# A change to a kernel

A Trainium2 kernel in Tile. Each change is traced through the code before it is run; then its result is given, and at the end why.

## The inputs

From the reference program:

~~~python
D_MODEL = 1024
BATCH = 1
SEQ = 1024
DEPTH = 1
CTX_LEN = 256
GRID_W = 64
D_CONV = 1024
CONV_W = 3
N_HEADS = 8
DK = 64
DV = 128
D_MLSTM = N_HEADS * DV
D_FF = 4 * D_MODEL
CHUNK = 128
N_DIR = 2
N_BRANCH = 2
EPS = 1e-6
STATE_SPLITS = (N_HEADS * DK, D_MLSTM, N_DIR * N_HEADS, N_DIR * N_HEADS)
REST_SPLITS = (N_HEADS * DK, D_MLSTM, D_CONV, D_CONV, D_CONV, N_BRANCH * D_MODEL)
COL_SPLITS = STATE_SPLITS + REST_SPLITS
D_IN = sum(COL_SPLITS)
N_STATE_COLS = sum(STATE_SPLITS)
COL_OFFSETS = tuple(np.cumsum(COL_SPLITS)[:-1].tolist())
STATE_OFFSETS = tuple(np.cumsum(STATE_SPLITS)[:-1].tolist())
F_GATE_OFFSET = N_HEADS * DK + D_MLSTM + N_DIR * N_HEADS
kernel_name = "hybrid_conv_mlstm_prefix_dit"
_drawn_inputs = setup_inputs
def setup_inputs(seed: int = 0) -> dict:
    key = jax.random.key(seed)
    ks = jax.random.split(key, 20)
    def nrm(k, shape, s):
        return jax.random.normal(k, shape, jnp.float32) * s
    b_in = nrm(ks[7], (DEPTH, D_IN), 0.02)
    b_in = b_in.at[:, F_GATE_OFFSET:F_GATE_OFFSET + N_DIR * N_HEADS].add(
        jnp.tile(jnp.linspace(3.0, 6.0, N_HEADS), N_DIR))
    return {
        "x": nrm(ks[0], (BATCH, SEQ, D_MODEL), 1.0),
        "c": nrm(ks[1], (BATCH, D_MODEL), 1.0),
        "ctx": nrm(ks[2], (BATCH, CTX_LEN, D_MODEL), 1.0),
        "c_ctx": nrm(ks[3], (D_MODEL,), 1.0),
        "w_mod": nrm(ks[4], (DEPTH, D_MODEL, 6 * D_MODEL), 0.5 * D_MODEL ** -0.5),
        "b_mod": nrm(ks[5], (DEPTH, 6 * D_MODEL), 0.02),
        "norm1_w": 1.0 + nrm(ks[6], (DEPTH, D_MODEL), 0.02),
        "w_in": nrm(ks[8], (DEPTH, D_MODEL, D_IN), D_MODEL ** -0.5),
        "b_in": b_in,
        "conv_w": nrm(ks[9], (DEPTH, CONV_W, D_CONV), 0.5),
        "mlstm_norm_w": 1.0 + nrm(ks[10], (DEPTH, D_MLSTM), 0.02),
        "w_conv_out": nrm(ks[11], (DEPTH, D_CONV, D_MODEL), D_CONV ** -0.5),
        "w_mlstm_out": nrm(ks[12], (DEPTH, D_MLSTM, D_MODEL), D_MLSTM ** -0.5),
        "w_out": nrm(ks[13], (DEPTH, D_MODEL, D_MODEL), D_MODEL ** -0.5),
        "norm2_w": 1.0 + nrm(ks[14], (DEPTH, D_MODEL), 0.02),
        "w_ff1": nrm(ks[15], (DEPTH, D_MODEL, D_FF), D_MODEL ** -0.5),
        "w_ff2": nrm(ks[16], (DEPTH, D_FF, D_MODEL), D_FF ** -0.5),
        "final_norm_w": 1.0 + nrm(ks[17], (D_MODEL,), 0.02),
    }
def setup_inputs(seed=0):
    import zlib
    import numpy as np
    out = dict(_drawn_inputs(seed))
    spreads = {}
    factors = {'ctx': 24.792,
     'c_ctx': 27.344,
     'norm1_w': 6.798,
     'mlstm_norm_w': 64.0,
     'norm2_w': 48.784,
     'final_norm_w': 8.045,
     'w_mlstm_out': 3.082}
    for name, (base, spread) in spreads.items():
        noise = np.random.default_rng([zlib.crc32(name.encode()), seed]).standard_normal(out[name].shape)
        drawn = base * np.exp(spread * noise) if base else spread * noise
        out[name] = __import__('jax').numpy.asarray(drawn.astype(out[name].dtype))
    for name, factor in factors.items():
        out[name] = (out[name] * factor).astype(out[name].dtype)
    return out
~~~

## The kernel

This version passes the check below. Parts that the changes do not touch are left out, as marked.

~~~python
from contextlib import ExitStack
import concourse.bass as bass
import concourse.tile as tile
from concourse import mybir
from concourse._compat import with_exitstack
F32 = mybir.dt.float32
F32R = mybir.dt.float32r
AF = mybir.ActivationFunctionType
ALU = mybir.AluOpType
PSUM = bass.MemoryType.PSUM
P = 128
D = 1024
KT = 8
T = 1024
TT = 8
NCTX = 2
H = 8
NF = 32
EPS = 1e-6
NPG = 37
NPG2 = 4
PUMP = 1300.0
F32N = (1, 2, 3, 4, 5, 8)
LO_G = (1, 4, 5, 6, 9, 11, 12, 15)
ORDER = (
    "x0 m0 x2 h0 m1 x3 o1 h3 o0 x1 n3 m2 m3 m4 h2 n2 o3 h1 r0 n1 o4 o2 y0 n0 r1 y1 c0 m6 f0 m5 m7 m9 o5 o6 f1 u0 r2 m8 y2 c1 "
    "f2 u1 o9 w0 o7 j1 c2 r3 o8 y3 u2 r4 m10 w1 z0 y4 c3 j0 m11 o11 f3 f4 j2 f5 f6 z1 c4 u3 g0 m12 m13 o10 m15 u4 g1 o13 r5 "
    "g2 y5 j4 m14 c5 o12 x7 o15 u5 r6 h7 o14 j3 r7 y6 c6 v0 y7 v1 x4 h4 u6 b0 j5 f7 x6 g3 c7 u7 n7 v2 x5 h6 j7 j6 g4 g5 h5 b1 "
    "g6 g7 x9 b2 x8 e0 n4 t1 n6 n5 f10 u10 f11 f12 t2 j10 u11 s1 f13 f14 t0 u14 u12 j12 s2 f15 h8 f16 u15 n8 g10 f17 j11 t3 "
    "u13 h9 j15 C0 s0 u17 n9 g11 u16 j13 g12 j14 f20 f21 g13 f22 f23 j17 s3 u20 j16 t5 g14 u21 g15 f24 s5 f25 f26 u25 u22 t4 "
# ... lines 31 to 37 stand in the diff
COLS = {}
_off = 0
for _name, _n in (("unit_b", NUNIT), ("n1", 8), ("n2", 8), ("mn", 8), ("cw", 24), ("bmod", 48), ("c2", 16)):
    COLS[_name] = (_off, _n)
    _off += _n
NCOL = _off
CST = {}
_off = 0
for _name, _n in (("ident", 128), ("mask", 256), ("ones", 128), ("ident2", 128), ("flip", 128), ("dsel", 128), ("t2", 64), ("tri", 256), ("e", 8), ("sel", 16), ("selt", 128), ("selc", 16), ("selct", 32), ("ec", 2), ("comb", 2)):
    if _name == "ident2":
        NCST0 = _off
    CST[_name] = (_off, _n)
    _off += _n
NCST = _off
@with_exitstack
def tile_block(ctx: ExitStack, tc: tile.TileContext, x, cx, w_mod1, w_mod, w_v0, w_v, w_unit, w_conv, w_mls, w_o, w_f1, w_f2, cols_d, rows_d, cst_d, out):
    nc = tc.nc
    pinned = [False]
    class Engine:
        def __init__(self, e):
            self.e = e
# ... lines 59 to 66 left out
    V, A, G, PE, SY = Engine(nc.vector), Engine(nc.scalar), Engine(nc.gpsimd), Engine(nc.tensor), nc.sync
    cpool = ctx.enter_context(tc.tile_pool(name="cpool", bufs=1))
    dpool = ctx.enter_context(tc.tile_pool(name="dpool", bufs=1, space=bass.MemoryType.DRAM))
    pg = ctx.enter_context(tc.tile_pool(name="pg", bufs=NPG))
    ws = ctx.enter_context(tc.tile_pool(name="ws", bufs=2))
    def dma(dst, src, pin=True):
        i = SY.dma_start(dst, src)
        if pin:
            tc.keep_in_program_order(i)
    uid = [0]
    def nm(s):
        uid[0] += 1
        return f"{s}_{uid[0]}"
    def page(shape, dt=F32, name="pg"):
        return pg.tile(shape, dt, tag="pg", name=nm(name))
    def half(name):
        return ws.tile([P, 512], F32, tag="half", name=nm(name), bufs=4)
# ... lines 84 to 94 left out
    ident, flip = C("ident"), C("flip")
    mask = C("mask").rearrange("p (d t) -> p d t", d=2)
    def split(src, hi, lo, eng_hi=None, eng_lo=None, pin=False):
        p, pinned[0] = pinned[0], pinned[0] or pin
        V.tensor_copy(hi, src) if eng_hi is V else A.activation(hi, src, AF.Copy)
        (eng_lo or G).tensor_tensor(lo, src, hi.bitcast(F32), op=ALU.subtract)
        pinned[0] = p
    def load_w_now(src, eng_lo=None, eng_hi=None):
        n = 1024
        st = ws.tile([P, n], F32, tag="wst", name=nm("wst"))
        dma(st, src, pin=False)
        hi = ws.tile([P, n], F32R, tag="whi", name=nm("whi"))
        lo = ws.tile([P, n], F32R, tag="wlo", name=nm("wlo"))
        split(st, hi, lo, eng_hi, eng_lo)
        return hi, lo
    stream, ready = [], []
    def fetch(n=1):
        while stream and len(ready) < n:
            ready.append(load_w_now(*stream.pop(0)))
    def take():
        fetch(1)
        w = ready.pop(0)
        fetch(1)
        return w
# ... lines 119 to 132 left out
    def keep(f):
        def call(*a, **kw):
            p, pinned[0] = pinned[0], True
            f(*a, **kw)
            pinned[0] = p
        return call
# ... lines 139 to 147 left out
    def bank(tag="g"):
        if tag == "g":
            pool = psg
            if psg2:
                pool = (psg, psg2[0])[turn[0] % 8 > 2]
                turn[0] += 1
            return pool.tile([P, 512], F32, tag="g", name=nm("psg"))
        return psm.tile([P, 512], F32, tag=tag, name=nm("ps" + tag), bufs=2 if tag == "o" else 1)
# ... lines 156 to 169 left out
    def wide(st, eng_hi=None, eng_lo=None):
        hi, lo = page([P, 1024], F32R, "whi"), page([P, 1024], F32R, "wlo")
        split(st, hi, lo, eng_hi, eng_lo, pin=True)
        return hi, lo
    def load_wide(src, **kw):
        st = page([P, 1024], name="wst")
        dma(st, src)
        return wide(st, **kw)
    def load_wide_s(src, **kw):
        st = ws.tile([P, 1024], F32, tag="wst", name=nm("wst"))
        dma(st, src)
        return wide(st, **kw)
    dma(cst0, cst_d[:, :NCST0])
    def rstd_of(xt, scratch):
        ss = ws.tile([P, 1], F32, tag="ss", name=nm("ss"))
        keep(A.activation)(scratch, xt, AF.Square, accum_out=ss)
        sd = ws.tile([P, 1], F32, tag="sd", name=nm("sd"))
        A.activation(sd, ss, AF.Sqrt, bias=eps_c, scale=1.0 / D)
        rs = ws.tile([P, 1], F32, tag="rs", name=nm("rs"))
        V.reciprocal(rs, sd)
        return rs
    def transposed(tiles, k):
        b = bank(("m0", "o", "m1", "o")[k % 4])
        for j, t in enumerate(tiles):
            PE.transpose(b[:, j * P : (j + 1) * P], xs[t][:, k * P : (k + 1) * P], ident)
        return b[:, : len(tiles) * P]
    comb = ws.tile([4, 2], F32, tag="comb", name="comb", bufs=1)
    dma(comb, cst_d[0:4, CST["comb"][0] : CST["comb"][0] + 2])
    mcol = bank("u")
# ... lines 199 to 201 left out
    def mod_load(n):
        w = page([P, 1024], name="wmod")
        dma(w, w_mod1[n // 2, n % 2])
        if n in F32N:
            return [(sil4, w)]
        hi, lo = [page([P, 1024], F32R, t_) if n % 2 else ws.tile([P, 1024], F32R, tag=t_, name=nm(t_)) for t_ in ("whi", "wlo")]
        A.activation(hi, w, AF.Copy)
        lows["o", n] = lambda: (G if n in LO_G else V).tensor_tensor(lo, w, hi.bitcast(F32), op=ALU.subtract)
        return [(silr, hi), (silr, lo)]
    def mod_rows(k):
        b = bank("o")[0:4, 0:256]
        for n in (2 * k, 2 * k + 1):
            ops = loads.pop(n)
            for j in range(4):
                for i, (a, w_) in enumerate(ops):
                    PE.matmul(b, a[:, 4 * (n % 2) + j, :], w_[:, j * 256 : j * 256 + 256], start=n % 2 == 0 and j == 0 and i == 0, stop=n % 2 == 1 and j == 3 and i == len(ops) - 1)
        return b
    def mod_cols(k, r):
        for s_ in range(2):
            PE.matmul(mcol[:, 4 * k + 2 * s_ : 4 * k + 2 * s_ + 2], r[:, s_ * P : (s_ + 1) * P], comb, start=True, stop=True)
        V.tensor_tensor(mod1[:, :, :, k], mcol[:, 4 * k : 4 * k + 4].rearrange("p (s v) -> p v s", s=2), bmod1[:, :, k][:, None, :].to_broadcast([P, 2, 2]), op=ALU.add)
        V.tensor_scalar(mod1[:, :, 1, k], mod1[:, :, 1, k], 1.0, col("n1", k), op0=ALU.add, op1=ALU.mult)
    hh_ = [page([P, T], F32R, "hh") for _ in range(KT)]
    hl_ = [page([P, T], F32R, "hl") for _ in range(KT)]
    def modulate(src, hi, sh, sc, i, keep=None):
        tmp = keep if keep is not None else half("mtmp")[:, : src.free_size()]
        if i % 2 and keep is None:
            A.activation(tmp, src, AF.Identity, bias=sh, scale=sc)
        else:
            V.tensor_scalar(tmp, src, sc, sh, op0=ALU.mult, op1=ALU.add)
        if hi is not None:
            A.activation(hi, tmp, AF.Copy)
        return tmp
    def modulate_split(src, hi, lo, sh, sc, i, keep=None):
        tmp = modulate(src, hi, sh, sc, i, keep)
        if hi is not None:
            (G if i % 2 else V).tensor_tensor(lo, tmp, hi.bitcast(F32), op=ALU.subtract)
    def cs_(k):
        return slice((k % 4) * 256, (k % 4) * 256 + 256)
    PASS = ((0, 0), (0, 1), (1, 0))
    def gemm_unit(w, act, rate=1.0):
        o = [bank(), bank()]
        for hf in range(2):
            for k in range(KT):
                for i, (a, b) in enumerate(PASS):
                    PE.matmul(o[hf], w[a][:, k * P : (k + 1) * P], act[b][k][:, hf * 512 : hf * 512 + 512], start=k == 0 and i == 0, stop=k == KT - 1 and i == 2)
                pump(650 * rate)
        return o
    hT = (hh_, hl_)
    def gemm_k(w, act, hf, o, k):
        for i, (a, b) in enumerate(PASS):
            for w_, o_ in zip(w, o):
                PE.matmul(o_, w_[a][:, k * P : (k + 1) * P], act[b][k][:, hf * 512 : hf * 512 + 512], start=k == 0 and i == 0, stop=k == KT - 1 and i == 2)
    def gemm_half(w, act, hf, o):
        for k in range(KT):
            gemm_k(w, act, hf, o, k)
    kb8 = cpool.tile([P, 4], F32, name="kb8")
    V.tensor_scalar(kb8, col("unit_b", U_K, 4), 0.125, None, op0=ALU.mult)
    def evac_k(p, kT, o, hf):
        A.activation(kT[:, hf * 512 : hf * 512 + 512], o, AF.Identity, bias=kb8[:, p : p + 1], scale=0.125)
    def evac_q(p, q2, o, hf):
        for hh in range(2):
            for dd in range(2):
                A.activation(
                    q2[hf][dd * 64 : dd * 64 + 64, hh, :], o[hh * 64 : hh * 64 + 64, :],
                    AF.Identity, bias=col("unit_b", U_Q + p)[hh * 64 : hh * 64 + 64, :],
                )
    for p in range(1, 4):
        stream += [(w_v[p - 1, :, 0:1024],), (w_v[p - 1, :, 1024:2048], V), (w_unit[U_K + p],), (w_unit[U_Q + p],)]
    stream += [(w_unit[U_O + h],) for h in range(H)]
    for n in range(KT):
        stream += [(w_unit[U_MB + n],), (w_mls[n],)]
    for j in range(KT):
        stream += [(w_unit[U_X + j],), (w_unit[U_GC + j],), (w_unit[U_GB + j],)]
    for n in range(KT):
# ... lines 277 to 283 stand in the diff
    def v_out(p):
        vb = wm.tile([P, 256], F32, tag="vb", name=nm("vb"), bufs=1)
        dma(vb, rows_d[0:1, p * 256 : p * 256 + 256].to_broadcast([P, 256]), pin=p == 0)
        va = [page([P, 2, 4, 129], name="va") for _ in range(2)]
        vc = wm.tile([P, 2, 2, 129], F32, tag="vc", name=nm("vc"), bufs=1)
        for t_ in (*va, vc):
            G.memset(t_[:, :, :, 128:129], 1.0)
        return va, vc, vb
    def load_v0(i):
        kn = min(3, KT - 3 * i)
        st = ws.tile([P, 1024], F32, tag="wst", name=nm("v0s"))[:, :864].rearrange("p (k n) -> p k n", n=288)
        dma(st[:, :kn, :], w_v0[:, 3 * i : 3 * i + kn, :])
        hi, lo = [ws.tile([P, 3, 288], F32R, tag=t_, name=nm(t_)) if i < 2 else page([P, 3, 288], F32R, t_) for t_ in ("whi", "wlo")]
        A.activation(hi[:, :kn, :], st[:, :kn, :], AF.Copy)
        lows["b", i] = lambda: V.tensor_tensor(lo[:, :kn, :], st[:, :kn, :], hi[:, :kn, :].bitcast(F32), op=ALU.subtract)
        return [(hi[:, k, :], lo[:, k, :]) for k in range(kn)]
    def begin_v(p):
        wts = []
        fetch(2)
        for _ in range(2):
            hi, lo = [w.rearrange("p (k n) -> p k n", n=256) for w in ready.pop(0)]
            wts += [(hi[:, k, :], lo[:, k, :]) for k in range(4)]
            fetch(1)
        return *v_out(p), wts, 256
    def chunk_v(p, c, vs):
        _, _, _, wts, n = vs
        o = bank()
        for k in range(KT):
# ... lines 312 to 316 left out
            for i, (a, b) in enumerate(((0, 0), (0, 1), (1, 0))):
                PE.matmul(o[:, :n], acts[a], wts[k][b], start=k == 0 and i == 0, stop=k == KT - 1 and i == 2)
# ... lines 319 to 321 left out
    def chunk_out(p, c, vs, o):
        va, vc, vb, _, _ = vs
        dst = va[c // 4][:, :, c % 4, 0:128] if c < 8 else vc[:, :, c - 8, 0:128]
        V.tensor_tensor(dst, o[:, 0:256].rearrange("p (h v) -> p h v", h=2), vb.rearrange("p (h v) -> p h v", h=2), op=ALU.add)
        if p == 0:
            for i in range(2):
                gd_ = (gz[:, i, 0:128].rearrange("p (d c h) -> p d c h", d=2, c=8)[:, :, c] if c < 8 else gz[:, i, 128:160].rearrange("p (d c h) -> p d c h", d=2, c=2)[:, :, c - 8])
                s_ = slice(i * 16, i * 16 + 16)
                V.tensor_tensor(gd_, o[:, 256 + i * 16 : 272 + i * 16].rearrange("p (d h) -> p d h", d=2), gb[:, s_].rearrange("p (d h) -> p d h", d=2), op=ALU.add)
    def proj_v(p):
        vs = begin_v(p)
        for c in (8, 9, 0, 1, 2, 3, 4, 5, 6, 7):
            chunk_out(p, c, vs, chunk_v(p, c, vs))
            if c == 5:
                fetch(1)
        return vs[:2]
    def proj_k(p):
        w = take() if p else wkq[0]
        kT = page([P, T], name="kT") if p else kT0
        if p:
            o = gemm_unit(w, hT)
            for hf in range(2):
                evac_k(p, kT, o[hf], hf)
        kcT = half("kcT")[:, 0:256]
        o = bank()
        for k in range(KT):
            for i, (a, b) in enumerate(PASS):
                PE.matmul(o[:, :256], w[a][:, k * P : (k + 1) * P], (hch, hcl)[b][k // 4][:, cs_(k)], start=k == 0 and i == 0, stop=k == KT - 1 and i == 2)
        pump(2600)
        A.activation(kcT, o[:, :256], AF.Identity, bias=kb8[:, p : p + 1], scale=0.125)
        return kT, kcT
    def proj_q(p):
        q2 = [page([P, 2, 512], name="q2") for _ in range(2)]
        o = gemm_unit(take(), hT)
        for hf in range(2):
            evac_q(p, q2, o[hf], hf)
        return q2
    gt = {n_: cpool.tile([P, 160 if n_ == "a" else 128], F32, name="gt_" + n_) for n_ in ("a", "wk", "gd")}
    ga = gt["a"]
    gv = {n_: t_[:, 0:128].rearrange("p (d c h) -> p d c h", d=2, c=8) for n_, t_ in gt.items()}
# ... lines 362 to 364 left out
    nmd = dpool.tile([2, P, P], F32, name="nmd")
    nmv = nmd.rearrange("i (d c h) t -> i d c h t", d=2, c=8)
    def gates():
# ... lines 368 to 379 left out
        A.activation(u, u, AF.Exp, scale=-1.0)
        V.tensor_scalar(v, u, 1.0, None, op0=ALU.add)
        V.tensor_scalar(r, v, -1.0, None, op0=ALU.add)
        V.tensor_tensor(r, u, r, op=ALU.subtract)
        V.reciprocal(rc, v)
        V.tensor_tensor(r, r, rc, op=ALU.mult)
        A.activation(v, v, AF.Ln)
        V.tensor_tensor(r, r, v, op=ALU.add)
        V.scalar_tensor_tensor(lf, f, 0.0, r, op0=ALU.min, op1=ALU.subtract)
# ... lines 389 to 417 left out
        at = small(128)
        for d in range(2):
            rows = slice(d * 64, d * 64 + 64)
# ... lines 421 to 441 left out
        V.tensor_reduce(mpr, sel, axis=mybir.AxisListType.X, op=ALU.add)
# ... lines 443 to 445 left out
        V.tensor_scalar(dg2, ident, ne, None, op0=ALU.mult)
        A.activation(dec, mpr, AF.Exp, bias=ne)
# ... lines 448 to 454 left out
        ts, td, nmr = small(128), small(64), small(256).rearrange("p (i t) -> p i t", i=2)
# ... lines 456 to 475 left out
    for t_ in wqz:
        G.memset(t_, 0.0)
    def mlstm(p, va, vc, kT, kcT, q2):
# ... lines 479 to 500 left out
        us = [page([P, 2, 4, 129], name="us") for _ in range(2)]
# ... lines 502 to 574 left out
        A.activation(ssq, ssq, AF.Sqrt, bias=eps_c, scale=1.0 / 128)
# ... lines 576 to 595 left out
    def feat(g, k):
        v, sl = (0, slice(g * 512, g * 512 + 512)) if g < 2 else (1, cs_(k))
        hi, lo = (hh_[k], hl_[k]) if g < 2 else (hch[k // 4], hcl[k // 4])
# ... lines 599 to 602 left out
    def square(t):
        xh = page([P, D], name="xh")
        ss = ws.tile([P, 1], F32, tag="ss", name=nm("ss"))
        A.activation(xh, xs[t], AF.Square, accum_out=ss)
        sd = ws.tile([P, 1], F32, tag="sd", name=nm("sd"))
        A.activation(sd, ss, AF.Sqrt, bias=eps_c, scale=1.0 / D)
        made["h", t] = xh, sd
    def hat(t):
        xh, sd = made.pop(("h", t))
        rs = ws.tile([P, 1], F32, tag="rs", name=nm("rs"))
        V.reciprocal(rs, sd)
        V.tensor_scalar(xh, xs[t], rs, None, op0=ALU.mult)
        xs[t] = xh
    def item(i):
# ... lines 617 to 620 left out
        elif op in "obz":
# ... lines 622 to 641 left out
        elif op == "u":
            hi, _, sh, sc = feat(g, k)
            made[op, n] = modulate(made.pop(("f", n)), hi, sh, sc, k)
        elif op == "j":
            hi, lo, _, _ = feat(g, k)
            (G if k % 2 else V).tensor_tensor(lo, made.pop(("u", n)), hi.bitcast(F32), op=ALU.subtract)
        elif op == "w":
            st = ws.tile([P, 1024], F32, tag="wst", name=nm("wst"))
            dma(st, w_unit[(U_K, U_Q)[n]])
            hi, lo = page([P, 1024], F32R, "whi"), page([P, 1024], F32R, "wlo")
# ... lines 652 to 658 left out
        elif op == "e":
            evac_k(0, kT0, accs[n][0], n)
            evac_q(0, q20, accs[n][1], n)
        elif op == "v":
            wv0.extend(load_v0(n))
        elif op == "t":
            made[op, n] = chunk_v(0, n, vs0)
        elif op == "s":
            chunk_out(0, n, vs0, made.pop(("t", n)))
        elif op == "C":
            dma(cst1, cst_d[:, NCST0:])
    pinned[0] = True
    for i in ORDER.split():
        item(i)
    pinned[0] = False
    pumps.append(gates())
    kT, kcT = proj_k(0)
    pumps.append(mlstm(0, *vs0[:2], kT, kcT, q20))
    for p in range(1, 4):
# ... lines 678 to 680 left out
        pumps.append(mlstm(p, va, vc, kT, kcT, q2))
    def evac2(o, f):
        for hf in range(2):
            f(o[hf], slice(hf * 512, hf * 512 + 512))
    Bh, Bl = [], []
    def o_unit(h):
        o = gemm_unit(take(), hT)
        while hsT[h] is None:
            pump_one()
        hi, lo = page([P, T], F32R, "Bh"), page([P, T], F32R, "Bl")
        def f(b, s):
            sg = half("sg")
            A.activation(sg, b, AF.Sigmoid, bias=col("unit_b", U_O + h))
            V.tensor_tensor(sg, sg, hsT[h][:, s], op=ALU.mult)
            split(sg, hi[:, s], lo[:, s], eng_lo=V)
        evac2(o, f)
        Bh.append(hi)
        Bl.append(lo)
# ... lines 699 to 703 left out
    psg2.append(ctx.enter_context(tc.tile_pool(name="psg2", bufs=5, space=PSUM)))
    pg2 = ctx.enter_context(tc.tile_pool(name="pg2", bufs=NPG2))
    def page2(shape, dt=F32, name="pg2"):
        return pg2.tile(shape, dt, tag="pg2", name=nm(name))
    def gated(mu, act, n, f, rate=0.0):
        om = gemm_unit(take(), hT, rate)
        sg = [half("sg") for _ in range(2)]
        for hf in range(2):
            A.activation(sg[hf], om[hf], AF.Sigmoid, bias=col("unit_b", mu + n))
        oy = gemm_unit(take(), act, rate)
        for hf in range(2):
            f(oy[hf], sg[hf], slice(hf * 512, hf * 512 + 512))
    m2 = cpool.tile([P, 4, 8], F32, name="m2")
    ones_r = pg2.tile([P, P], F32R, tag="ones", name="ones_r", bufs=1)
    V.tensor_copy(ones_r, C("ones"))
    def mod_rest():
        for s in range(4):
            acc = page([P, D], name="macc")
            for k in range(KT):
                st = pg2.tile([P, D], F32, tag="mst", name=nm("mst"), bufs=1)
                dma(st, w_mod[k * P : (k + 1) * P, s * D : (s + 1) * D], pin=False)
                if k == 0:
                    V.tensor_scalar(acc, st, sil[:, k, 0:1], None, op0=ALU.mult)
                else:
                    V.scalar_tensor_tensor(acc, st, sil[:, k, 0:1], acc, op0=ALU.mult, op1=ALU.add)
                yield
            hl2 = [page([P, 2, 512], F32R, "mhl") for _ in range(2)]
            for hf in range(2):
                split(acc[:, hf * 512 : hf * 512 + 512], hl2[hf][:, 0], hl2[hf][:, 1], eng_lo=V)
            yield
            yield
            for hf in range(2):
                b = bank()
                for i in range(2):
                    PE.matmul(b, ones_r, hl2[hf][:, i], start=i == 0, stop=i == 1)
                pr = half("mpr").rearrange("p (k j) -> p k j", k=4)
                V.tensor_tensor(pr, b.rearrange("p (k j) -> p k j", k=4), ident[:, None, :].to_broadcast([P, 4, P]), op=ALU.mult)
# ... lines 741 to 750 stand in the diff
        return g
    pumps.append(mod_rest())
    t2 = []
    for n in range(KT):
        t = page2([P, T], name="t2") if n < NPG2 else page([P, T], name="t2")
        gated(U_MB, B, n, lambda b, sg, s: V.tensor_tensor(t[:, s], b, sg, op=ALU.mult), MOD_RATE)
        t2.append(t)
    Ah, Al, Af = [], [], []
    def split_a():
        hi, lo = page([P, T], F32R, "Ah"), page([P, T], F32R, "Al")
        split(Af.pop(0), hi, lo)
        Ah.append(hi)
        Al.append(lo)
    for j in range(KT):
        o = gemm_unit(take(), hT, MOD_RATE)
        xin = page([P, T], name="xin")
        evac2(o, lambda b, s: A.activation(xin[:, s], b, AF.Identity, bias=col("unit_b", U_X + j)))
        o = gemm_unit(take(), hT, MOD_RATE)
        evac2(o, lambda b, s: V.scalar_tensor_tensor(xin[:, s], b, col("unit_b", U_GC + j), xin[:, s], op0=ALU.add, op1=ALU.mult))
        a = page([P, T], name="cva")
        V.tensor_scalar(a, xin, col("cw", 8 + j), None, op0=ALU.mult)
        av = a.rearrange("p (r t) -> p r t", t=64)
        uv = xin.rearrange("p (r t) -> p r t", t=64)
        V.scalar_tensor_tensor(av[:, :, 1:64], uv[:, :, 0:63], col("cw", j), av[:, :, 1:64], op0=ALU.mult, op1=ALU.add)
        V.scalar_tensor_tensor(av[:, :, 0:63], uv[:, :, 1:64], col("cw", 16 + j), av[:, :, 0:63], op0=ALU.mult, op1=ALU.add)
        o = gemm_unit(take(), hT, MOD_RATE)
        evac2(o, lambda b, s: V.scalar_tensor_tensor(a[:, s], b, col("unit_b", U_GB + j), a[:, s], op0=ALU.add, op1=ALU.mult))
        Af.append(a)
        if j < 4:
            split_a()
    while Af:
        split_a()
    drain()
    for n in range(KT):
        def f(b, sg, s):
            V.tensor_tensor(sg, b, sg, op=ALU.mult)
            G.tensor_tensor(t2[n][:, s], t2[n][:, s], sg, op=ALU.add)
        gated(U_MA, (Ah, Al), n, f)
    Mh, Ml = [], []
    for n in range(KT):
        hi, lo = page([P, T], F32R, "Mh"), page([P, T], F32R, "Ml")
        split(t2[n], hi, lo, eng_lo=V if n % 2 else G)
        Mh.append(hi)
# ... lines 794 to 803 stand in the diff
        for q in range(4):
            w = take()
            for kk in range(2):
                k = 2 * q + kk
                for j, b in enumerate(bs):
                    t = 4 * tg + j
                    for i, (a_, w_) in enumerate(PASS):
                        PE.matmul(b, (Mh, Ml)[a_][k][:, t * P : (t + 1) * P], w[w_][:, kk * 512 : kk * 512 + 512], start=k == 0 and i == 0, stop=k == KT - 1 and i == 2)
        for j, b in enumerate(bs):
            t = 4 * tg + j
            tmp = half("otmp")
            keep(V.tensor_tensor)(tmp, b, g1[:, s_], op=ALU.mult)
            (G if j % 2 else V).tensor_tensor(x1[t][:, s_], x1[t][:, s_], tmp, op=ALU.add)
    def norm2(tg):
        hats = []
        for t in range(4 * tg, 4 * tg + 4):
            xh = page([P, D], name="xh")
# ... lines 821 to 837 stand in the diff
            dma(x1[t], x[t * P : (t + 1) * P, :])
    load_x1(0)
    out_proj(0, 0)
    load_x1(1)
# ... lines 842 to 932 stand in the diff
        yc = 0 if t < TT - 1 else YC
# ... lines 934 to 940 stand in the diff
        k, n = w.shape
        return np.ascontiguousarray(w.reshape(KT, P, n // P, P).transpose(2, 1, 0, 3).reshape(n // P, P, KT * P))
    def colv(v):
        return v.reshape(-1, P).T
    w_in, b_in = i["w_in"][0], i["b_in"][0]
    o = {}
    o["x"] = i["x"][0]
    o["cx"] = i["ctx"][0]
    wm_ = i["w_mod"][0]
    o["w_mod1"] = wm_[:, : 2 * D].reshape(2, 4, P, 2, KT, P).transpose(4, 0, 2, 1, 3, 5).reshape(KT, 2, P, 1024)
    o["w_mod"] = wm_[:, 2 * D :]
    wv = w_in[:, 512:1536]
    v0 = np.concatenate([wv[:, 0:256], w_in[:, 1536:1568]], axis=1)
    o["w_v0"] = v0.reshape(KT, P, 288).transpose(1, 0, 2)
    o["w_v"] = wv[:, 256:].reshape(KT, P, 3, 256).transpose(2, 1, 0, 3).reshape(3, P, KT * 256)
    reg = [(0, 512), (1568, 512), (2080, 1024), (3104, 1024), (4128, 1024), (5152, 1024), (6176, 2048)]
    o["w_unit"] = units(np.concatenate([w_in[:, s : s + n] for s, n in reg], axis=1))
    o["w_conv"] = units(i["w_conv_out"][0])
    o["w_mls"] = units(i["w_mlstm_out"][0])
    o["w_o"] = i["w_out"][0].reshape(4, 2, P, 2, 512).transpose(3, 0, 2, 1, 4).reshape(2, 4, P, 1024)
    o["w_f1"] = units(i["w_ff1"][0])
    o["w_f2"] = i["w_ff2"][0]
    bm = i["b_mod"][0].reshape(6, D)
# ... lines 964 to 971 left out
    o["rows"] = np.concatenate([b_in[512:1568], i["final_norm_w"]])[None, :]
    r = np.arange(P)
    eye = np.eye(P)
    d_, c_, h_ = r // 64, (r // 8) % 8, r % 8
# ... lines 976 to 981 left out
    sel = (d_ * 8 + h_)[:, None] == dh[None, :]
# ... lines 983 to 986 left out
    cst = {
        "ident": eye, "ident2": eye, "flip": eye[::-1], "dsel": (d_[:, None] == d_[None, :]) * 1.0,
# ... lines 989 to 991 left out
        "sel": sel * 1.0, "selt": rows128(sel.T * 1.0), "selc": rows128(selc * 1.0), "selct": rows128(selc.T * 1.0),
# ... lines 993 to 998 left out
def kernel(**inputs):
# ... lines 1000 to 1006 left out
    for name, a in _layout({k: _np.asarray(v) for k, v in inputs.items()}).items():
        arrays[f"in_{name}_dram"] = a
        args.append(nc.dram_tensor(f"in_{name}_dram", a.shape, _mybir.dt.from_np(a.dtype), kind="ExternalInput").ap())
    args.append(nc.dram_tensor("out_0_dram", (T, D), F32, kind="ExternalOutput").ap())
# ... lines 1011 to 1013 left out
    return r.results[0]["out_0_dram"].reshape(1, T, D)
~~~

## The check

Each version is built for the chip and then run in the instruction-level simulator with its race detector on. The run must end, and the outputs must be finite and agree with the reference within bounds. A version can fail by a data race, a semaphore race, a deadlock, NaN or inf, wrong values, a read of memory that it has not written, or a refusal by the build. The simulator fills memory that was never written with NaN and refuses most reads of bytes that still belong to an earlier tile. Tile gives a tile its slot at its first write; tiles of one tag take their slots in the order in which the code first writes them, while other ready work may be reordered; a deadlock over slots is found when the kernel is built. The race detector takes semaphore waits and drains, with what follows from them, as order. Queue order serves between TensorE's matmuls and transposes, except in the row-tile case below; on another engine it does not order a compute instruction's write after an earlier compute instruction's read, whatever the distance. It also counts as data races, when nothing orders them, two engines on one PSUM bank and 32-partition quadrant, reads included; two matmuls from different row tiles of one tiling mode into one bank and quadrant; and two Pool instructions in which different Q7 cores both read or both write the same 16 partitions, the cores being counted from each operand's start partition. A wait on an engine's compute instruction covers its earlier compute instructions. Most reads of SBUF or PSUM bytes last written under another tensor's name are refused, padding included.

## Change 1, to the kernel above

~~~diff
--- before.py
+++ after.py
@@ -31,7 +31,6 @@
     "f27 j25 g16 u26 j22 s4 j21 g17 j26 u24 u27 t6 e1 j27 s6 t7 j20 u23 j23 s7 j24 t8 s8 t9 s9 "
 )
 MOD_RATE = 0.16
-CUTS = (0, 384, 704, 1024)
 YC = 448
 U_K, U_Q, U_O, U_X, U_GC, U_GB, U_MA, U_MB = 0, 4, 8, 16, 24, 32, 40, 48
 NUNIT = 56
@@ -277,7 +276,6 @@
         stream += [(w_unit[U_MA + n],), (w_conv[n],)]
     for _ in range(2):
         stream += [(w_o[hf, q], V if q % 2 else G) for hf in range(2) for q in range(4)]
-    stream += [(w_f1[f],) for f in range(2, NF)]
     gb = wm.tile([P, 32], F32, name="gb", bufs=1)
     dma(gb, rows_d[0:1, 1024:1056].to_broadcast([P, 32]))
     gz = wm.tile([P, 2, 160], F32, tag="e", name="gz", bufs=3)
@@ -741,10 +739,10 @@
                 V.tensor_reduce(m2[:, s, 4 * hf : 4 * hf + 4], pr, axis=mybir.AxisListType.X, op=ALU.add)
             V.tensor_tensor(m2[:, s], m2[:, s], col("bmod", 16 + 8 * s, 8), op=ALU.add)
         V.scalar_tensor_tensor(m2[:, 2], m2[:, 2], 1.0, col("n2", 0, 8), op0=ALU.add, op1=ALU.mult)
-    def grow(s):
+    def grow(s, bs=None):
         g = page([P, D], name="grow")
         for hf in range(2):
-            b = bank()
+            b = bs[hf] if bs else bank()
             for k in range(4):
                 PE.transpose(b[:, k * P : (k + 1) * P], m2[:, s, 4 * hf + k : 4 * hf + k + 1].to_broadcast([P, P]), ident)
             A.copy(g[:, hf * 512 : hf * 512 + 512], b)
@@ -794,10 +792,17 @@
         Ml.append(lo)
     g1 = grow(0)
     x1 = [None] * TT
-    h2f = [page([P, 2, 512], name="h2f") for _ in range(4)]
-    h2h = [page([P, T], F32R, "h2h") for _ in range(KT)]
-    h2l = [page([P, T], F32R, "h2l") for _ in range(KT)]
-    h2 = (h2h, h2l)
+    x1s = dpool.tile([TT, P, D], F32, name="x1s")
+    f0 = [page([P, 2, 512], name="f0") for _ in range(4)]
+    f1 = []
+    ops = {}
+    def feat2(fs, k):
+        return fs[k // 2][:, k % 2, :]
+    def operand(i):
+        ops[i] = [(page([P, 2, 512], F32R, "oh"), page([P, 2, 512], F32R, "ol")) for _ in range(2)]
+    def part(i, k):
+        hi, lo = ops[i][k // 2]
+        return hi[:, k % 2, :], lo[:, k % 2, :]
     def out_proj(tg, hf):
         s_ = slice(hf * 512, hf * 512 + 512)
         bs = [bank() for _ in range(4)]
@@ -821,17 +826,16 @@
             rs = rstd_of(x1[t], xh)
             V.tensor_scalar(xh, x1[t], rs, None, op0=ALU.mult)
             hats.append(xh)
+            dma(x1s[t], x1[t], pin=False)
         return hats
-    def h2_features(tg, hats):
-        sl = slice(tg * 512, tg * 512 + 512)
-        for k in range(KT):
-            b = bank()
-            for j, xh in enumerate(hats):
-                PE.transpose(b[:, j * P : (j + 1) * P], xh[:, k * P : (k + 1) * P], ident)
-            if tg == 0:
-                modulate_split(b, None, None, m2[:, 1, k : k + 1], m2[:, 2, k : k + 1], k, keep=h2f[k // 2][:, k % 2, :])
-            else:
-                modulate_split(b, h2h[k][:, sl], h2l[k][:, sl], m2[:, 1, k : k + 1], m2[:, 2, k : k + 1], k)
+    def h2_feature(hats, fs, k, b):
+        for j, xh in enumerate(hats):
+            PE.transpose(b[:, j * P : (j + 1) * P], xh[:, k * P : (k + 1) * P], ident)
+        sh, sc = m2[:, 1, k : k + 1], m2[:, 2, k : k + 1]
+        if k >= 4:
+            A.activation(feat2(fs, k), b, AF.Identity, bias=sh, scale=sc)
+        else:
+            V.tensor_scalar(feat2(fs, k), b, sc, sh, op0=ALU.mult, op1=ALU.add)
     def load_x1(tg):
         for t in range(4 * tg, 4 * tg + 4):
             x1[t] = page2([P, D], name="x1") if t < NPG2 else page([P, D], name="x1")
@@ -842,91 +846,294 @@
     out_proj(0, 1)
     hats = norm2(0)
     out_proj(1, 0)
-    h2_features(0, hats)
-    w1_0 = [load_wide(w_f1[f], eng_lo=V) for f in range(2)]
+    for k in range(KT):
+        h2_feature(hats, f0, k, bank())
+    NP = NF // 2
+    fq = [dpool.tile([NP, P, n], F32, name=f"fq{i}") for i, n in enumerate((512, 1024, 1024, 1024))]
+    raw, aw = {}, {}
+    def load_row(p, n, own=False):
+        st = page([P, 1024], name="wst") if own else ws.tile([P, 1024], F32, tag="wst", name=nm("wst"))
+        dma(st, w_f1[n], pin=False)
+        raw.setdefault(p, []).append(st)
+    def load_pair(p):
+        for n in (p, p + NP):
+            load_row(p, n)
+    L, R = slice(0, 512), slice(512, 1024)
+    def first_row(p, home=None):
+        hi, lo = [home([P, 1024], F32R, t_) if home else ws.tile([P, 1024], F32R, tag=t_, name=nm(t_)) for t_ in ("whi", "wlo")]
+        split(raw[p][0], hi, lo, eng_lo=V)
+        aw[p, "a"] = hi, lo
+    def sums(p):
+        a, c = raw[p]
+        s12, s34 = page([P, 1024], name="s12"), page([P, 1024], name="s34")
+        V.tensor_tensor(s12[:, L], c[:, L], c[:, R], op=ALU.add)
+        V.tensor_tensor(s12[:, R], s12[:, L], a[:, L], op=ALU.subtract)
+        V.tensor_tensor(s34[:, L], a[:, L], c[:, L], op=ALU.subtract)
+        V.tensor_tensor(s34[:, R], a[:, R], s12[:, R], op=ALU.subtract)
+        aw[p, "f"] = s12, s34
+    def second_row(p):
+        s12, s34 = aw.pop((p, "f"))
+        c = raw.pop(p)[1]
+        for n_, s_ in (("s12", s12), ("s34", s34)):
+            hi, lo = page2([P, 1024], F32R, "sh"), page2([P, 1024], F32R, "sl")
+            split(s_, hi, lo, eng_lo=V)
+            aw[p, n_] = hi, lo
+        t = page([P, 2, 512], F32R, "a22")
+        split(c[:, R], t[:, 0], t[:, 1], eng_lo=V)
+        aw[p, "d"] = t[:, 0], t[:, 1]
+    FACTOR = {1: ("a", 0, "B11"), 2: ("a", 4, "B21"), 3: ("s34", 4, "B22"), 4: ("d", 0, "T4"), 5: ("s12", 0, "T1"), 6: ("s12", 4, "T2"), 7: ("s34", 0, "T3")}
+    def product(p, m, o, more=False, last=True):
+        n_, k0, b_ = FACTOR[m]
+        w = aw[p, n_]
+        for k in range(4):
+            act = part(b_, k)
+            for i, (a, b) in enumerate(PASS):
+                keep(PE.matmul)(o, w[a][:, (k0 + k) * P : (k0 + k + 1) * P], act[b], start=not more and k == 0 and i == 0, stop=last and k == 3 and i == 2, skip_group_check=True)
+    for p in range(2):
+        load_row(p, p, own=True)
+        first_row(p, (page2, page)[p])
     out_proj(1, 1)
+    for i in ("B11", "B21"):
+        operand(i)
     for k in range(KT):
-        split(h2f[k // 2][:, k % 2, :], h2h[k][:, 0:512], h2l[k][:, 0:512], eng_hi=V if k % 2 else A, eng_lo=G if k % 2 else V)
+        h_, l_ = part("B11" if k < 4 else "B21", k % 4)
+        split(feat2(f0, k), h_, l_, eng_hi=V if k % 2 else A, eng_lo=V)
     hats = norm2(1)
-    g2 = grow(3)
-    NB = 4
-    fw = None
-    def load_fw():
-        w = page([P, D], name="fw")
-        dma(w, rows_d[0:1, 1056:2080].to_broadcast([P, D]))
-        return w
-    fetch(2)
-    for blk in range(NF // NB):
-        fh = [page([P, T], F32R, "fh") for _ in range(NB)]
-        fl = [page([P, T], F32R, "fl") for _ in range(NB)]
-        w2 = []
-        def relu2(f, b, hf):
-            s = slice(hf * 512, hf * 512 + 512)
-            r = half("relu")
-            A.activation(r, b, AF.Relu)
-            A.activation(r, r, AF.Square)
-            split(r, fh[f][:, s], fl[f][:, s], eng_hi=V, eng_lo=V)
-        def load_w2(f):
-            w2.append(load_wide_s(w_f2[(blk * NB + f) * P : (blk * NB + f + 1) * P, :]))
-        for f in range(NB):
-            if blk == 0 and f == 0:
-                for hf in range(2):
-                    if hf:
-                        h2_features(1, hats)
-                    o = [bank(), bank()]
-                    gemm_half(w1_0, h2, hf, o)
-                    for i in range(2):
-                        relu2(i, o[i], hf)
-            elif blk or f > 1:
-                o = gemm_unit(take(), h2)
-                for hf in range(2):
-                    relu2(f, o[hf], hf)
-            load_w2(f)
-        last = blk == NF // NB - 1
-        for tp in range(1 if last else TT // 2):
-            o = [[bank(), bank()] for _ in range(2)]
-            for fs in (range(NB - 1), range(NB - 1, NB)):
-                for j in range(2):
-                    t = 2 * tp + j
-                    for f in fs:
-                        for i, (a_, w_) in enumerate(PASS):
-                            for hf in range(2):
-                                PE.matmul(o[j][hf], (fh, fl)[a_][f][:, t * P : (t + 1) * P], w2[f][w_][:, hf * 512 : hf * 512 + 512], start=f == 0 and i == 0, stop=f == NB - 1 and i == 2)
-            for j in range(2):
-                t = 2 * tp + j
-                for hf in range(2):
-                    s = slice(hf * 512, hf * 512 + 512)
+    fb = [bank() for _ in range(8)]
+    fturn = [0]
+    def fbank():
+        fturn[0] += 1
+        return fb[(fturn[0] - 1) % 8]
+    us, xb, fc = {}, {}, {}
+    def m1(p):
+        xb[p] = fbank()
+        product(p, 1, xb[p])
+        us[p] = half("u2")
+        A.copy(us[p], xb[p])
+    def m2_(p):
+        product(p, 2, xb[p], more=True)
+        fc[p] = page([P, 1024], name="fc"), page([P, 1024], name="fd")
+        A.activation(fc[p][0][:, L], xb.pop(p), AF.Relu)
+    def rest(p, ahead=()):
+        y = fbank()
+        product(p, 6, y)
+        u2 = us.pop(p)
+        V.tensor_tensor(u2, y, u2, op=ALU.add)
+        if p in xb:
+            m2_(p)
+        c, d = fc.pop(p)
+        w_ = fbank()
+        product(p, 7, w_, last=True)
+        z = fbank()
+        product(p, 5, z)
+        u4 = half("u4")
+        V.tensor_tensor(u4, z, u2, op=ALU.add)
+        V.tensor_tensor(d[:, R], w_, u4, op=ALU.add)
+        v = fbank()
+        product(p, 3, v)
+        V.tensor_tensor(c[:, R], v, u4, op=ALU.add)
+        A.activation(c[:, R], c[:, R], AF.Relu)
+        A.activation(c, c, AF.Square)
+        dma(fq[0][p], c[:, L], pin=False)
+        product(p, 4, w_, more=True)
+        V.tensor_tensor(d[:, L], w_, u2, op=ALU.add)
+        A.activation(d, d, AF.Relu)
+        A.activation(d, d, AF.Square)
+        dma(fq[1][p], d, pin=False)
+        g_, h_ = page([P, 1024], name="f12"), page([P, 1024], name="f34")
+        V.tensor_tensor(g_[:, L], c[:, R], d[:, R], op=ALU.add)
+        V.tensor_tensor(g_[:, R], g_[:, L], c[:, L], op=ALU.subtract)
+        V.tensor_tensor(h_[:, L], c[:, L], c[:, R], op=ALU.subtract)
+        V.tensor_tensor(h_[:, R], d[:, L], g_[:, R], op=ALU.subtract)
+        dma(fq[2][p], g_, pin=False)
+        dma(fq[3][p], h_, pin=False)
+    EARLY = 2
+    for p in range(EARLY):
+        m1(p)
+    f1 += [page([P, 2, 512], name="f1") for _ in range(4)]
+    for k in range(KT):
+        h2_feature(hats, f1, k, fb[EARLY + k % (8 - EARLY)])
+    fturn[0] = EARLY
+    for p in range(EARLY):
+        m2_(p)
+        load_row(p, p + NP)
+    sums(0)
+    second_row(0)
+    t2f = [page([P, 2, 512], name="t2f") for _ in range(2)]
+    for k in range(4):
+        V.tensor_tensor(feat2(f0, k), feat2(f1, k), feat2(f0, k), op=ALU.subtract)
+        V.tensor_tensor(feat2(t2f, k), feat2(f1, 4 + k), feat2(f0, k), op=ALU.subtract)
+        if k == 0:
+            operand("T2")
+        split(feat2(t2f, k), *part("T2", k), eng_lo=V)
+    operand("T3")
+    for k in range(4):
+        V.tensor_tensor(feat2(f1, k), feat2(f1, 4 + k), feat2(f1, k), op=ALU.subtract)
+        split(feat2(f1, k), *part("T3", k), eng_lo=V)
+    for i, src in (("T1", lambda k: feat2(f0, k)), ("B22", lambda k: feat2(f1, 4 + k)), ("T4", lambda k: feat2(f0, 4 + k))):
+        operand(i)
+        for k in range(4):
+            if i == "T4":
+                V.tensor_tensor(src(k), src(k), feat2(t2f, k), op=ALU.subtract)
+            split(src(k), *part(i, k), eng_lo=V)
+    for p in range(NP):
+        if p + 1 < NP:
+            if p + 1 >= EARLY:
+                first_row(p + 1)
+            sums(p + 1)
+            if p + 2 < NP:
+                load_pair(p + 2)
+        if p >= EARLY:
+            m1(p)
+        rest(p)
+        if p + 1 < NP:
+            second_row(p + 1)
+    g2 = grow(3, fb[0:2])
+    X, Y = fb[0:4], fb[4:8]
+    SRC = {1: (0, 0), 2: (1, 0), 4: (1, 1), 5: (2, 0), 6: (2, 1), 7: (3, 0), 3: (3, 1)}
+    wq = {}
+    def quarter(q, k, dst=None):
+        if dst is None:
+            if k % 2 == 0:
+                wq[q, k // 2] = page([P, 2, 512], name="wq")
+            dst = wq[q, k // 2][:, k % 2, :]
+        r = (k + NP * (q // 2)) * P
+        dma(dst, w_f2[r : r + P, (q % 2) * 512 : (q % 2) * 512 + 512], pin=False)
+    def wblock(q, k):
+        return wq[q, k // 2][:, k % 2, :]
+    def ring(n_, i, dt):
+        return ws.tile([P, 1024], dt, tag=n_, name=nm(n_)) if i % 4 < 2 else page([P, 1024], dt, n_)
+    steps = [(m, k) for m in (1, 5, 2, 6, 7, 3, 4) for k in range(NP)]
+    made2 = {}
+    def prepare(i):
+        m, k = steps[i]
+        st = ring("wst", i, F32)
+        t_, h_ = SRC[m]
+        dma(st[:, L], fq[t_][k][:, h_ * 512 : h_ * 512 + 512], pin=False)
+        b = st[:, R]
+        if m == 1:
+            quarter(0, k)
+            b = wblock(0, k)
+        elif m == 5:
+            quarter(1, k)
+            V.tensor_tensor(wblock(0, k), wblock(1, k), wblock(0, k), op=ALU.subtract)
+            b = wblock(0, k)
+        elif m == 2:
+            quarter(2, k, b)
+        elif m == 6:
+            quarter(3, k)
+            V.tensor_tensor(wblock(0, k), wblock(3, k), wblock(0, k), op=ALU.subtract)
+            b = wblock(0, k)
+        elif m == 7:
+            V.tensor_tensor(b, wblock(3, k), wblock(1, k), op=ALU.subtract)
+        elif m == 3:
+            b = wblock(3, k)
+        else:
+            quarter(2, k, b)
+            V.tensor_tensor(b, b, wblock(0, k), op=ALU.subtract)
+        hi, lo = ring("whi", i, F32R), ring("wlo", i, F32R)
+        if m in (2, 7, 4):
+            split(st, hi, lo, eng_lo=V)
+        else:
+            split(st[:, L], hi[:, L], lo[:, L], eng_lo=V)
+            split(b, hi[:, R], lo[:, R], eng_lo=V)
+        made2[i] = hi, lo
+    def step(i, ts, o, more, last):
+        m, k = steps[i]
+        ab = made2[i]
+        for j in ts:
+            for n_, (a, b) in enumerate(PASS):
+                keep(PE.matmul)(o[j], ab[a][:, j * P : (j + 1) * P], ab[b][:, R], start=not more and k == 0 and n_ == 0, stop=last and k == NP - 1 and n_ == 2, skip_group_check=True)
+    def four(name):
+        t = [page2([P, 2, 512], name=name) for _ in range(2)]
+        return [t[j // 2][:, j % 2, :] for j in range(4)]
+    def residual(o, u, t, hf):
+        s = slice(hf * 512, hf * 512 + 512)
+        if u is not None:
+            V.tensor_tensor(u, o, u, op=ALU.add)
+            o = u
+        tmp = half("ftmp")
+        V.tensor_tensor(tmp, o, g2[:, s], op=ALU.mult)
+        V.tensor_tensor(x1[t][:, s], x1[t][:, s], tmp, op=ALU.add)
+    def load_rows(ts):
+        for t in ts:
+            x1[t] = page([P, D], name="x1")
+            dma(x1[t], x1s[t], pin=False)
+    fw = [None]
+    AHEAD = 3
+    LAST = 4
+    tail = len(steps) - LAST
+    for i in range(AHEAD):
+        prepare(i)
+    for i in range(tail):
+        m, k = steps[i]
+        if i + AHEAD < len(steps):
+            prepare(i + AHEAD)
+        step(i, range(4), Y if m in (5, 6, 3) else X, m in (2, 4), True)
+        if m == 2 and k == 0:
+            load_rows(range(4))
+        if m == 7 and k == 0:
+            load_rows(range(4, 8))
+            fw[0] = page([P, D], name="fw")
+            dma(fw[0], rows_d[0:1, 1056:2080].to_broadcast([P, D]))
+        if k == NP - 1:
+            if m == 1:
+                ua, ub = four("ua"), four("ub")
+                for j in range(4):
+                    A.copy(ua[j], X[j])
+            elif m == 5:
+                for j in range(4):
+                    V.tensor_tensor(ub[j], Y[j], ua[j], op=ALU.add)
+            elif m == 2:
+                for j in range(4):
+                    residual(X[j], None, j, 0)
+            elif m == 6:
+                for j in range(4):
+                    V.tensor_tensor(ua[j], Y[j], ua[j], op=ALU.add)
+                    V.tensor_tensor(ub[j], Y[j], ub[j], op=ALU.add)
+            elif m == 7:
+                for j in range(4):
                     tmp = half("ftmp")
-                    V.tensor_tensor(tmp, o[j][hf], g2[:, s], op=ALU.mult)
-                    (V if last else G).tensor_tensor(x1[t][:, s], x1[t][:, s], tmp, op=ALU.add)
-                if last:
+                    V.tensor_tensor(tmp, X[j], ub[j], op=ALU.add)
+                    V.tensor_tensor(tmp, tmp, g2[:, R], op=ALU.mult)
+                    V.tensor_tensor(x1[4 + j][:, R], x1[4 + j][:, R], tmp, op=ALU.add)
+                    tmp = half("ftmp")
+                    V.tensor_tensor(tmp, ua[j], g2[:, L], op=ALU.mult)
+                    V.tensor_tensor(x1[4 + j][:, L], x1[4 + j][:, L], tmp, op=ALU.add)
+            else:
+                for j in range(4):
+                    residual(Y[j], ub[j], j, 1)
+                for t in range(4):
                     y = page([P, D], name="y")
                     rs = rstd_of(x1[t], y)
-                    if fw is None:
-                        fw = load_fw()
-                    V.scalar_tensor_tensor(y, x1[t], rs, fw, op0=ALU.mult, op1=ALU.mult)
+                    V.scalar_tensor_tensor(y, x1[t], rs, fw[0], op0=ALU.mult, op1=ALU.mult)
                     dma(out[t * P : (t + 1) * P, :], y, pin=False)
-    for t in range(2, TT):
-        cuts = CUTS if t == TT - 1 else (0, 512, 1024)
-        y = page([P, D], name="y")
-        xf = page([P, D], name="xf")
+    for i in range(tail + AHEAD, len(steps)):
+        prepare(i)
+    for j in range(4):
+        t = 4 + j
+        cuts = (0, 512) if j < 3 else (0, 288, 512)
+        n = len(cuts)
+        y, xf = page([P, D], name="y"), page([P, D], name="xf")
         ss = ws.tile([P, 4], F32, tag="ss4", name=nm("ss4"))
-        n = len(cuts) - 1
-        rows = slice(t * P, (t + 1) * P)
-        for c in range(n):
-            s = slice(cuts[c], cuts[c + 1])
-            w = cuts[c + 1] - cuts[c]
-            o = bank()[:, :w]
-            for f in range(NB):
-                for i, (a_, w_) in enumerate(PASS):
-                    PE.matmul(o, (fh, fl)[a_][f][:, rows], w2[f][w_][:, s], start=f == 0 and i == 0, stop=f == NB - 1 and i == 2)
+        A.activation(y[:, R], x1[t][:, R], AF.Square, accum_out=ss[:, 0:1])
+        V.tensor_scalar(ss[:, 0:1], ss[:, 0:1], 1.0 / D, EPS, op0=ALU.mult, op1=ALU.add)
+        G.tensor_tensor(xf[:, R], x1[t][:, R], fw[0][:, R], op=ALU.mult)
+        for c in range(1, n):
+            s = slice(cuts[c - 1], cuts[c])
+            w = cuts[c] - cuts[c - 1]
+            for i in range(tail, len(steps)):
+                m, k = steps[i]
+                ab = made2[i]
+                for n_, (a, b) in enumerate(PASS):
+                    keep(PE.matmul)(X[j][:, s], ab[a][:, j * P : (j + 1) * P], ab[b][:, 512 + cuts[c - 1] : 512 + cuts[c]], start=False, stop=i == len(steps) - 1 and n_ == 2, skip_group_check=True)
             tmp = half("ftmp")[:, :w]
-            V.tensor_tensor(tmp, o, g2[:, s], op=ALU.mult)
+            V.tensor_tensor(tmp, X[j][:, s], g2[:, s], op=ALU.mult)
             V.tensor_tensor(x1[t][:, s], x1[t][:, s], tmp, op=ALU.add)
             A.activation(y[:, s], x1[t][:, s], AF.Square, accum_out=ss[:, c : c + 1])
             if c + 1 < n:
-                V.tensor_scalar(ss[:, c : c + 1], ss[:, c : c + 1], 1.0 / D, EPS if c == 0 else ss[:, c - 1 : c], op0=ALU.mult, op1=ALU.add)
-            (V if c + 1 == n else G).tensor_tensor(xf[:, s], x1[t][:, s], fw[:, s], op=ALU.mult)
+                V.tensor_scalar(ss[:, c : c + 1], ss[:, c : c + 1], 1.0 / D, ss[:, c - 1 : c], op0=ALU.mult, op1=ALU.add)
+            (V if c + 1 == n else G).tensor_tensor(xf[:, s], x1[t][:, s], fw[0][:, s], op=ALU.mult)
         rs = ws.tile([P, 2], F32, tag="rs2", name=nm("rs2"))
         A.activation(rs[:, 0:1], ss[:, n - 1 : n], AF.Sqrt, bias=ss[:, n - 2 : n - 1], scale=1.0 / D)
         V.reciprocal(rs[:, 1:2], rs[:, 0:1])
@@ -934,7 +1141,7 @@
         if yc:
             A.activation(y[:, :yc], xf[:, :yc], AF.Copy, scale=rs[:, 1:2])
         V.tensor_scalar(y[:, yc:], xf[:, yc:], rs[:, 1:2], None, op0=ALU.mult)
-        dma(out[rows, :], y, pin=False)
+        dma(out[t * P : (t + 1) * P, :], y, pin=False)
 def _layout(i):
     import numpy as np
     def units(w):
~~~

### Trace

1. The diff, hunk by hunk.
 - `CUTS` is removed, and the `w_f1` entries leave `stream`.
 - `grow` takes optional banks.
 - `h2f`/`h2h`/`h2l` give way to DRAM tile `x1s`, pages `f0`, `f1` and operand pages.
 - `norm2` stores `x1` to DRAM; `h2_feature` takes a bank.
 - The first FFN matrix becomes seven products per row pair (`fb` banks, `fq` DRAM, tags pg, pg2, wst, whi, wlo, half).
 - The second matrix becomes 7 × 16 steps in `X`, `Y`, with `wq` pages and a new tail on `cuts`.

2. Is `stream` still balanced? `out_proj` runs four times with four `take()` each, 16 in all. The `w_o` entries number 2 × 8 = 16, in hf order 0,1,0,1. After the last one `fetch(1)` finds an empty list. `CUTS` had its only printed use in the replaced tail. Closed.

3. First-layer algebra. `a` holds A11|A12 and `c` holds A21|A22. The `sums` lines give S1 = A21+A22, S2 = S1−A11, S3 = A11−A21, S4 = A12−S2. Features: `f0[k]` becomes B12−B11 = T1, `t2f` = B22−T1 = T2, `f1[k]` = B22−B12 = T3, and "T4" is B21−T2. Outputs: c L = P1+P2. u2 = P1+P6, u4 = u2+P5, c R = P3+u4, d R = P7+u4, and d L = P7+P4+u2 with P4 already negated. All four blocks are the Winograd identities. The split of `f1[4+k]` for "B22" comes after its uses in T2 and T3 and does not alter it.

4. Do accumulations survive between products? `product(p, 2, xb[p], more=True)` has `start=False`, so it needs the bits set by P1. The Trainium skill (PSUM) says a `first_mm` clears only its own bank and quadrants, and that VectorE/ScalarE accesses leave the bits alone. For p=0,1 the banks are fb[0] and fb[1]. The features use `fb[2 + k % 6]`, so 2..7,2,3. Then fturn=2: rest(0) takes 2,3,4,5 and rest(1) takes 6,7,0,1, after `m2_(1)` has emptied bank 1. For p=2 m1 takes 2 and rest takes 3,4,5,6. `w_` is never handed out again before P4. The bits hold.

5. PSUM slots. `bank()` sends turns 3..7 of every 8 to psg2 (bufs=5) and 3 to psg. Eight consecutive calls need 5 and 3 at any phase. The size of psg is in omitted lines, but the pattern needs three. After `fb` no `bank()` call follows: `grow(3, fb[0:2])` takes the given ones. No slot wait arises.

6. Page slots (37) before the loop. With out_proj(1,1) pending: Mh/Ml 16, g1 1, x1[4..7] 4, f0 4, raw 2, whi/wlo of row 1 2 = 29. Then B11/B21 8 replace Mh/Ml and g1: 20; hats 4: 24. After the `x1` stores, f1 and both fc: f0 4, f1 4, B 8, fc 2, raw1 1, row-1 a gone, a22 1 = 20, after a short rise for s12/s34. t2f 2, T2 4, T3 4: 30. f1's lower half dies (28), T1 makes 32, f0's lower half dies (30), B22 makes 34, f1 ends (32), T4 makes 36, and the end is 32. Every peak is at most 36.

7. Page slots in the pair loop. Operands 28. p=0: fc0, fc1, a22, s12, s34 = 33, fd 34, f12/f34 36. p=1: 28+fc+a22+2+fd+2 = 35. p=7: a22, 2, 2, 2 = 35. At p=15 no sums: 33. The pages of `rest` free after their stores, before `second_row` needs one more. Fits.

8. Could `wst` (2 slots) lock? At p=0 `load_pair(2)` wants two while c1 is live. The second load waits for `second_row(1)`, which comes later in code. Is anything there behind that load? `second_row(1)` needs c1, s12/s34, four pg2 slots freed by rest(0), and one page. None is a later wst tile, and the DMAs traced behind the load in this loop have `pin=False`, so it holds no pinned chain. Closed. whi/wlo hold rows p and p+1 only, which is two.

9. pg2 (4 slots). x1[0..3] end with norm2(0)'s stores; row 0's whi/wlo use two until `m2_(0)`. Then sh/sl ×2 are four, replaced after each rest. Later ua and ub take 2+2 once these are dead. Fits.

10. Second layer. A11=cL, A12=dL, A21=cR, A22=dR, and g_, h_ hold S1,S2 and S3,S4. `SRC` matches each m. `wblock(0)` goes B11, T1, T2; m=7 builds B22−B12; m=4 builds B21−T2. `X` = P1, copied to ua. ub = P1+P5. `X`+P2 goes to x1[0..3] L. ua = P1+P6, ub gains P6. `X` = P7 (start), giving x1[4..7] R with ub and L with ua. `Y` = P3 with ub gives x1[0..3] R. P4 accumulates in `X` for x1[4..7] L. All four quarters are complete.

11. Page slots there, worst at m=7. i=64, rows 64..67 prepared: q0 8, q1 6, q3 8, g2 1, x1 4, whi/wlo of 66,67 4 = 31. Loading x1[4..7] and fw gives 36. i=67: prepare(70) adds wst, whi, wlo beside 67's two, with q1 at 5: 8+5+8+1+8+1+5 = 36. i=68 is also 36. i=64's own prepare is 33. The earlier m=6 peak is 8+8+8+1+4+5 = 34. Under 37.

12. Ring and tail. prepare(i+3) at iteration i reuses the slot of step i−1, already issued. tail=108; prepare reaches 110, then 111 after the loop. 108,109 sit in ws and 110,111 in pages, all alive for the four row blocks. For j=3 the cuts (0,288,512) give widths 288 and 224. ss[0] = ΣR/D+EPS, ss[1] adds its share, and Sqrt closes the sum; n=2 and n=3 index validly.

13. Legality and ownership. New VectorE adds have one PSUM input each (`y`,u2; `X`,ub). GpSimd gets only `xf`, x1 and fw, all SBUF. `fq` and `x1s` blocks are all written under their own names before the loads, and Tile orders DRAM tiles by tracked accesses. In the last row TensorE writes one slice of `X[3]` while VectorE reads another; the skill's PSUM page calls that a collision, but Tile serialises one tensor's bank between two engines.

14. Weighing. The riskiest new access is the x1[4..7] and fw load at m=7, at 36 of 37 pages; step 11's sum closes it. Next is the waiting wst load, closed by the unpinned DMAs behind it. Products add some rounding growth, but the hi/lo passes keep near-fp32 accuracy. The forecast is a pass, with remaining doubt on scheduling and on omitted lines.

Verdict before the run: it passes the check (chance of passing: 82 in 100).

### Result

The version passed the check. It also gave the right result on a Trainium2 chip.

## Why change 1 passed

A near version deadlocked:

~~~text
DeadlockException: Deadlock detected!
Tile wst_1540_9341 (needed by I-9342, InstDMACopy from kernel.py::72) is waiting for a slot of tag 'wst' of pool 'ws' (bufs=2); all of that tag's slots are held by wst_1536_9333, wst_1537_9335.
If the tiles on a line above must be live at the same time, raise bufs= for their tag or give some of them another tag.
  line 1225, in kernel: with _tile.TileContext(nc) as tc:
~~~

From that version to this one (the hunks that bear on the fault; 3 others are left out):

~~~diff
--- before.py
+++ after.py
@@ -852,13 +852,14 @@
     fq = [dpool.tile([NP, P, n], F32, name=f"fq{i}") for i, n in enumerate((512, 1024, 1024, 1024))]
     raw, aw = {}, {}
+    def load_row(p, n, own=False):
+        st = page([P, 1024], name="wst") if own else ws.tile([P, 1024], F32, tag="wst", name=nm("wst"))
+        dma(st, w_f1[n], pin=False)
+        raw.setdefault(p, []).append(st)
     def load_pair(p):
-        raw[p] = []
         for n in (p, p + NP):
-            st = ws.tile([P, 1024], F32, tag="wst", name=nm("wst"))
-            dma(st, w_f1[n], pin=False)
-            raw[p].append(st)
+            load_row(p, n)
     L, R = slice(0, 512), slice(512, 1024)
-    def first_row(p, own=False):
-        hi, lo = [page([P, 1024], F32R, t_) if own else ws.tile([P, 1024], F32R, tag=t_, name=nm(t_)) for t_ in ("whi", "wlo")]
+    def first_row(p, home=None):
+        hi, lo = [home([P, 1024], F32R, t_) if home else ws.tile([P, 1024], F32R, tag=t_, name=nm(t_)) for t_ in ("whi", "wlo")]
         split(raw[p][0], hi, lo, eng_lo=V)
         aw[p, "a"] = hi, lo
@@ -889,9 +890,7 @@
             for i, (a, b) in enumerate(PASS):
                 keep(PE.matmul)(o, w[a][:, (k0 + k) * P : (k0 + k + 1) * P], act[b], start=not more and k == 0 and i == 0, stop=last and k == 3 and i == 2, skip_group_check=True)
-    w_ahead = 3
-    load_pair(0)
-    first_row(0)
-    load_pair(1)
-    first_row(1)
+    for p in range(2):
+        load_row(p, p, own=True)
+        first_row(p, (page2, page)[p])
     out_proj(1, 1)
     for i in ("B11", "B21"):
@@ -960,4 +957,5 @@
     for p in range(EARLY):
         m2_(p)
+        load_row(p, p + NP)
     sums(0)
     second_row(0)
~~~

It could most easily have broken where the first `w_f1` rows are loaded ahead of `out_proj(1, 1)`. That call still takes `w_o` weights through the same `wst` tag, which has `bufs=2`.

The near version ran `load_pair(0)`, `first_row(0)`, `load_pair(1)` there. Pair 0 fills both slots (wst_1536, wst_1537), and `first_row(0)` takes names 1538 and 1539. wst_1540, the waiter in the message, is therefore the first row of pair 1. Row a of pair 0 is last read in `sums(0)` and row c in `second_row(0)`, both after `out_proj(1, 1)`. The full cycle is likely this: later `w_o` loads queue behind wst_1540 in the tag's code order, while the pages needed on the way to `sums(0)`, where the first of the two slots would come free, wait for tiles that `out_proj(1, 1)` must finish with. The message names only the waiter and holders.

This version uses `load_row(p, p, own=True)`, so the early rows take `pg` pages. `first_row(p, (page2, page)[p])` keeps their splits out of `whi`/`wlo`, which `w_o` also needs. `load_row(p, p + NP)` puts c0 and c1 into `wst` only after `out_proj(1, 1)`, exactly two tiles. The deciding rule, tiles of one tag taking slots in code order, is Tile's and is stated under The check; the message confirms the two-slot limit.

The trace in hindsight. The forecast was right. Recounted: 29 pages before `out_proj(1, 1)`, 36 at most in the pair loop, 36 at i=64, 67 and 68. Step 6 counts the early rows as pages and step 9 places row 0's split in `pg2`, but neither asks why they stay out of `wst`; step 8 tests that tag only inside the pair loop, so the most fragile place was closed indirectly. Step 5 rests on the left-out size of `psg`. The pass settles the doubts over page, `pg2` and bank slots in the build, and the rounding doubt for these inputs; the chip run separately gave the right result.

To carry over. When weights are prefetched ahead of a phase that still streams through the same tag, check that no prefetched tile held past that phase fills the tag's slots, since the phase's own loads queue behind it.
